# A change to a kernel

A Trainium2 kernel in Tile. Each change is traced through the code before it is run; then its result is given, and at the end why.

## The inputs

From the reference program:

~~~python
D_MODEL = 1024
BATCH = 1
SEQ = 2048
DEPTH = 1
DEC_BATCH = 8
DEC_SEQ = 4
PAST_LEN = 512
PAGE_SIZE = 128
MIX_WIDTH = D_MODEL
DIFF_WIDTH = MIX_WIDTH // 2
RET_WIDTH = MIX_WIDTH - DIFF_WIDTH
DIFF_V_DIM = 128
N_DIFF_HEADS = DIFF_WIDTH // DIFF_V_DIM
DIFF_QK_DIM = DIFF_V_DIM // 2
ROT_DIM = DIFF_QK_DIM // 4
ROPE_THETA = 500000.0
RET_V_DIM = 128
N_RET_HEADS = RET_WIDTH // RET_V_DIM
RET_QK_DIM = RET_V_DIM // 2
RET_THETA = 10000.0
RET_CHUNK = 128
Q_BLOCK = 128
D_FF = -(-8 * D_MODEL // (3 * 256)) * 256
NORM_EPS = 1e-6
SUBLN_EPS = 1e-5
SPLIT_SIZES = (
    N_DIFF_HEADS * 2 * DIFF_QK_DIM,
    N_DIFF_HEADS * 2 * DIFF_QK_DIM,
    N_DIFF_HEADS * DIFF_V_DIM,
    N_RET_HEADS * RET_QK_DIM,
    N_RET_HEADS * RET_QK_DIM,
    N_RET_HEADS * RET_V_DIM,
    RET_WIDTH,
)
IN_WIDTH = sum(SPLIT_SIZES)
SPLIT_POINTS = tuple(int(s) for s in np.cumsum(SPLIT_SIZES)[:-1])
kernel_name = 'hymba_diffattn_retnet_step'
_drawn_inputs = setup_inputs
def setup_inputs(seed: int = 0) -> dict:
    key = jax.random.key(seed)
    ks = jax.random.split(key, 16)
    n_pages = PAST_LEN // PAGE_SIZE
    n_used = DEC_BATCH * n_pages
    n_phys = n_used + max(1, n_used // 4)
    def normal(k, shape, scale):
        return jax.random.normal(k, shape, jnp.float32) * scale
    page_table = jax.random.permutation(ks[0], n_phys)[:n_used].reshape(DEC_BATCH, n_pages).astype(jnp.int32)
    return {
        'x_prompt': normal(ks[1], (BATCH, SEQ, D_MODEL), 1.0),
        'x_sample': normal(ks[2], (DEC_BATCH, DEC_SEQ, D_MODEL), 1.0),
        'cache_diff_k': normal(ks[3], (DEPTH, n_phys, PAGE_SIZE, N_DIFF_HEADS, 2, DIFF_QK_DIM), 1.0),
        'cache_diff_v': normal(ks[4], (DEPTH, n_phys, PAGE_SIZE, N_DIFF_HEADS, DIFF_V_DIM), 1.0),
        'state_ret': normal(ks[5], (DEPTH, DEC_BATCH, N_RET_HEADS, RET_QK_DIM, RET_V_DIM), 0.5),
        'page_table': page_table,
        'norm_mix_g': 1.0 + normal(ks[6], (DEPTH, D_MODEL), 0.02),
        'w_in': normal(ks[7], (DEPTH, D_MODEL, IN_WIDTH), D_MODEL ** -0.5),
        'diff_lambda': normal(ks[8], (DEPTH, 4, DIFF_QK_DIM), 0.1),
        'diff_subln_g': 1.0 + normal(ks[9], (DEPTH, DIFF_V_DIM), 0.02),
        'w_out': normal(ks[10], (DEPTH, MIX_WIDTH, D_MODEL), MIX_WIDTH ** -0.5),
        'norm_ffn_g': 1.0 + normal(ks[11], (DEPTH, D_MODEL), 0.02),
        'w_ffn_in': normal(ks[12], (DEPTH, D_MODEL, 2 * D_FF), D_MODEL ** -0.5),
        'w_ffn_out': normal(ks[13], (DEPTH, D_FF, D_MODEL), D_FF ** -0.5),
        'norm_final_g': 1.0 + normal(ks[14], (D_MODEL,), 0.02),
    }
def setup_inputs(seed=0):
    import zlib
    import numpy as np
    out = dict(_drawn_inputs(seed))
    spreads = {}
    factors = {'diff_subln_g': 4.954, 'norm_ffn_g': 4.475, 'norm_final_g': 2.864}
    for name, (base, spread) in spreads.items():
        noise = np.random.default_rng([zlib.crc32(name.encode()), seed]).standard_normal(out[name].shape)
        drawn = base * np.exp(spread * noise) if base else spread * noise
        out[name] = __import__('jax').numpy.asarray(drawn.astype(out[name].dtype))
    for name, factor in factors.items():
        out[name] = (out[name] * factor).astype(out[name].dtype)
    return out
~~~

## The kernel

This version passes the check below. Parts that the changes do not touch are left out, as marked.

~~~python
import math
from contextlib import ExitStack
from itertools import chain
import numpy as np
import concourse.bacc as bacc
import concourse.bass as bass
import concourse.tile as tile
from concourse import mybir
from concourse.bass_utils import run_bass_kernel_spmd
F32 = mybir.dt.float32
F32R = mybir.dt.float32r
BF16 = mybir.dt.bfloat16
# ... lines 13 to 15 left out
AX = mybir.AxisListType
PSUM = bass.MemoryType.PSUM
DRAM = bass.MemoryType.DRAM
P = 128
S = 2048
DB = 8
DT = 4
NS = DB * DT
T = S + NS
D = 1024
KT = D // P
NQ = S // P
NH = 4
DFF = 2816
NF = DFF // P
PAST = 512
NPG = PAST // P
EPS = 1e-6
SUB_EPS = 1e-5
LAM_INIT = 0.8 - 0.6 * math.exp(-0.3 * 0)
QK_SCALE = 0.125
def bc(ap, axis, shape):
    return ap.unsqueeze(axis).broadcast_to(shape)
class Step:
    def __init__(self, nc, tc, a):
        self.nc, self.tc, self.a = nc, tc, a
    def run(self):
        tc = self.tc
        with (
            tc.tile_pool(name="dram", bufs=1, space=DRAM) as dram,
            tc.tile_pool(name="const", bufs=1) as const,
        ):
            self.qk_d = [dram.tile([2, NH, 2, 2, 64, 512], F32R, name=f"qk_d{g}") for g in range(4)]
            self.cat_d = dram.tile([T, D], F32, name="cat_d")
            self.v_d = dram.tile([S, NH * P], F32, name="v_d")
            self.x2_d = dram.tile([T, D], F32, name="x2_d")
# ... lines 52 to 61 stand in the diff
            self.gate_s = kp.tile([NS, 512], F32, name="gate_s")
            self.rv_s = kp.tile([NS, 512], F32, name="rv_s")
            self.projection()
            self.mixer(keep)
            self.ffn()
    def constants(self, pool):
        nc, a = self.nc, self.a
        def load(name, shape, dt=F32):
            t = pool.tile(shape, dt, name=name)
            nc.gpsimd.dma_start(t, a[name])
            return t
        self.ident = load("ident", [P, P])
        self.identb = load("identb", [P, P], BF16)
# ... lines 75 to 92 stand in the diff
    def rsqrt_mean(self, out, ss, n, eps, eng=None):
        nc = self.nc
        w = out.shape[-1]
        (eng or nc.vector).tensor_scalar(out, ss, 1.0 / n, eps, ALU.mult, ALU.add)
        nc.gpsimd.tensor_tensor(out, out, self.half[: out.shape[0], :w], ALU.pow)
    def split(self, hi, lo, src):
        nc = self.nc
        nc.scalar.copy(hi, src)
        nc.vector.tensor_tensor(lo, src, hi.bitcast(F32), ALU.subtract)
    def rope(self, out, x, t, m, off, width, units):
        nc, rp = self.nc, self.rope_t
        hw = width // 2
        tmp = self.rows.tile([P, units, width], F32, tag="rtmp", name="rtmp", bufs=1)
        cos = rp[:m, t, off : off + width]
        sin = rp[:m, t, off + width : off + 2 * width]
        nc.vector.tensor_tensor(
            tmp[:m, :, :hw], x[:, :, hw:width], bc(sin[:, :hw], 1, [m, units, hw]), ALU.mult
        )
        nc.vector.tensor_tensor(
            tmp[:m, :, hw:], x[:, :, :hw], bc(sin[:, hw:], 1, [m, units, hw]), ALU.mult
        )
        nc.vector.tensor_tensor(
            out[:, :, :width], x[:, :, :width], bc(cos, 1, [m, units, width]), ALU.mult
        )
        nc.vector.tensor_tensor(out[:, :, :width], out[:, :, :width], tmp[:m], ALU.add)
    def projection(self):
        nc, tc, a = self.nc, self.tc, self.a
        order = (1, 2, 0, 3, 5, 4)
        with (
            tc.tile_pool(reuse_waits="tile", name="pa", bufs=1) as pa,
            tc.tile_pool(reuse_waits="tile", name="px", bufs=1) as px,
            tc.tile_pool(reuse_waits="tile", name="pw", bufs=1) as pw,
            tc.tile_pool(reuse_waits="tile", name="rows", bufs=2) as rows,
            tc.tile_pool(reuse_waits="tile", name="early", bufs=2, side="right") as early,
            tc.tile_pool(reuse_waits="tile", name="ps", bufs=1, space=PSUM) as ps,
        ):
            self.rows, self.ps, self.early = rows, ps, early
# ... lines 130 to 138 left out
            for g in range(4):
                tiles = [4 * g + i for i in range(4)] + ([NQ] if g == 0 else [])
# ... lines 141 to 149 left out
                for kp in range(KT // 2):
# ... lines 151 to 154 left out
                    for j in range(2):
                        gk = gmix[:, 2 * kp + j : 2 * kp + j + 1]
                        nc.scalar.activation(h[:, j], xr[:, j], AF.Copy, scale=gk)
                        nc.vector.scalar_tensor_tensor(
                            l[:, j], xr[:, j], gk, h[:, j].bitcast(F32), ALU.mult, ALU.subtract
                        )
                    xh.append(h)
                    xl.append(l)
                    load_w(order[0], kp)
                if g == 0:
# ... lines 165 to 167 left out
                    nc.vector.tensor_tensor(xsr, xsr, bc(gmix, 2, [P, KT, NS]), ALU.mult)
# ... lines 169 to 172 left out
                for i, t in enumerate(tiles):
# ... lines 174 to 179 left out
                n = len(tiles)
                self.rsqrt_mean(rstd[:, :n], ss[:, :n], D, EPS)
                nc.vector.tensor_scalar(rstd8[:, :n], rstd[:, :n], QK_SCALE, None, ALU.mult)
                rqk, gate = {}, {}
                for bi, b in enumerate(order):
# ... lines 185 to 187 left out
                    for i, t in enumerate(tiles):
                        m = NS if t == NQ else P
                        z = ps.tile([P, 512], F32, tag="z", name="z", bufs=3)
# ... lines 191 to 228 left out
    def fold(self, pool, z, n):
# ... lines 230 to 232 left out
        nc.vector.tensor_tensor(zs, z[:NS, :n], zs, ALU.add)
        return zs
    def put_qk(self, b, t, m, z, scale):
        nc, a, rows, ps = self.nc, self.a, self.rows, self.ps
# ... lines 237 to 243 left out
        tp = ps.tile([P, NH, P], F32, tag="tp", name="tp", bufs=2)
# ... lines 245 to 255 left out
        if j == 3:
            for sp, src in ((0, self.qk_hi), (1, self.qk_lo)):
                for mp in range(2):
                    nc.gpsimd.dma_start(
                        self.qk_d[t // 4][b, :, mp, sp].rearrange("h d t -> d h t"),
                        src[64 * mp : 64 * mp + 64],
                    )
    def rope_in_place(self, x, t, m):
# ... lines 264 to 266 left out
        nc.vector.tensor_tensor(tmp[:m, :, :8], x[:, :, 8:16], bc(sin[:, :8], 1, [m, 8, 8]), ALU.mult)
        nc.vector.tensor_tensor(tmp[:m, :, 8:], x[:, :, :8], bc(sin[:, 8:], 1, [m, 8, 8]), ALU.mult)
        nc.vector.tensor_tensor(x[:, :, :16], x[:, :, :16], bc(cos, 1, [m, 8, 16]), ALU.mult)
        nc.vector.tensor_tensor(x[:, :, :16], x[:, :, :16], tmp[:m], ALU.add)
    def put_v(self, t, m, z, scale):
        nc, a = self.nc, self.a
        if t == NQ:
            nc.scalar.activation(self.vs, z[:m], AF.Copy, scale=scale)
            nc.sync.dma_start(a["v_sample"], self.vs)
# ... lines 276 to 280 left out
    def gated_out(self, m, o, gt, dst):
# ... lines 282 to 287 left out
        cat = rows.tile([P, 512], F32, tag="rcat", name="rcat", bufs=2)
        for h in range(NH):
            c = slice(P * h, P * h + P)
            nc.vector.scalar_tensor_tensor(
                cat[:m, c], o[:m, h, :], ss[:m, h : h + 1], gt[:m, c], ALU.mult, ALU.mult
            )
        nc.sync.dma_start(dst, cat[:m])
    def retention(self, t, rot, gt, rv):
        nc, a, rows, ps = self.nc, self.a, self.rows, self.ps
        flat = rot.rearrange("p u d -> p (u d)")
        tp = ps.tile([P, 4, P], F32, tag="tp", name="tp", bufs=2)
# ... lines 299 to 302 left out
        sm = rows.tile([P, NH, P], F32, tag="sm", name="sm", bufs=2)
        ops = []
        for e in range(2):
            r = slice(64 * e, 64 * e + 64)
            sp = ps.tile([P, 2, P], F32, tag="r", name="sp", bufs=3)
            for j in range(2):
                nc.tensor.matmul(sp[:, j, :], rt[r, 2 + j, :], rt[r, j, :], start=True, stop=True)
            nc.vector.tensor_tensor(sm[:, e::2, :], sp, self.rmask[:, e::2, :], ALU.mult)
        for e in range(2):
            r = slice(64 * e, 64 * e + 64)
            op = ps.tile([P, 2, P], F32, tag="r", name="op", bufs=3)
            for j in range(2):
                h = 2 * j + e
                nc.tensor.matmul(
                    op[:, j, :], sm[:, h, :], rv[:, P * h : P * h + P], start=True, stop=self.state is None
# ... lines 318 to 320 left out
            ops.append(op)
        kd = rows.tile([P, NH, 64], F32, tag="kd", name="kd", bufs=2)
        nc.vector.tensor_tensor(kd, rot[:, 4:, :], bc(self.rdec[:, 4:8], 2, [P, NH, 64]), ALU.mult)
        up = ps.tile([P, 2, P], F32, tag="r", name="up", bufs=3)
# ... lines 325 to 327 left out
        st = rows.tile([P, 2, P], F32, tag="state", name="state", bufs=2)
        for j in range(2):
            if self.state is None:
                nc.vector.tensor_copy(st[:, j, :], up[:, j, :])
            else:
                nc.vector.scalar_tensor_tensor(
                    st[:, j, :], self.state[:, j, :], self.rdec[:, 8 + j : 9 + j], up[:, j, :], ALU.mult, ALU.add
                )
        self.state = st
        if t == NQ - 1:
            nc.sync.dma_start(a["ret_prompt"].rearrange("(j p) e -> p j e", p=P), st)
        o = rows.tile([P, NH, P], F32, tag="ro", name="ro", bufs=2)
        for e in range(2):
            nc.vector.tensor_tensor(
                o[:, e::2, :], ops[e], bc(self.rdec[:, e:4:2], 2, [P, 2, P]), ALU.mult
            )
        self.gated_out(P, o, gt, self.cat_d[P * t : P * t + P, 512:])
    def sample_retention(self, pool, ps):
# ... lines 346 to 362 left out
        tp = ps.tile([P, 8, NS], F32, tag="t", name="stp")
# ... lines 364 to 368 left out
        sp = ps.tile([NS, NH, NS], F32, tag="t", name="ssp")
        for h in range(NH):
            nc.tensor.matmul(sp[:, h, :], rt[:64, 4 + h, :], rt[:64, h, :], start=True, stop=True)
        sm = pool.tile([NS, NH, NS], F32, name="ssm")
        nc.vector.tensor_tensor(sm, sp, smask, ALU.mult)
        qm = pool.tile([P, NH, 4, NS], F32, name="sqm")
        for h in range(NH):
            nc.vector.tensor_tensor(qm[:, h], bm, bc(rt[:, h, :], 1, [P, 4, NS]), ALU.mult)
        yield -1.7
        op = ps.tile([NS, NH, P], F32, tag="z", name="sop")
        for h in range(NH):
            nc.tensor.matmul(op[:, h, :], sm[:, h, :], rv[:m, P * h : P * h + P], start=True, stop=False)
# ... lines 381 to 384 left out
        nc.vector.tensor_tensor(o[:m], op, bc(sdec[:, 0:4], 2, [m, NH, P]), ALU.mult)
# ... lines 386 to 388 left out
        nc.vector.tensor_tensor(
# ... lines 390 to 392 left out
            ALU.mult,
        )
        for j in range(4):
            km = pool.tile([NS, NH, 2, 64], F32, tag="skm", name="skm", bufs=1)
            for c in range(2):
                nc.vector.tensor_scalar(
                    km[:, :, c, :], kd[:, :, c, :], bmr[:, 2 * j + c : 2 * j + c + 1], None, ALU.mult
                )
            up = ps.tile([P, NH, P], F32, tag="z", name="sup")
# ... lines 402 to 409 left out
            for h in range(NH):
                nc.vector.scalar_tensor_tensor(
                    sr[:, j, h, :], sr[:, j, h, :], float(self.gamma[h] ** DT), up[:, h, :], ALU.mult, ALU.add
# ... lines 413 to 415 left out
    def decode(self, dc, ps):
        nc, a = self.nc, self.a
        pt = dc.tile([P, DB * NPG], I32, name="pt")
        nc.sync.dma_start(pt, a["pages"].partition_broadcast(P))
# ... lines 420 to 423 left out
        nc.vector.tensor_scalar(ptf, ptf, float(P), piota, ALU.mult, ALU.add)
# ... lines 425 to 433 left out
        nc.vector.scalar_tensor_tensor(coef, dsel[:, 1:2], self.neglam, dsel[:, 0:1], ALU.mult, ALU.add)
# ... lines 435 to 452 left out
        for half in range(2):
            bs = slice(4 * half, 4 * half + 4)
            sn = ps.tile([P, 512], F32, tag="t", name="dsn")
# ... lines 456 to 463 left out
            sm = dc.tile([P, NS], F32, tag="dsm", name="dsm", bufs=1)
            nc.vector.tensor_tensor(sm, sn[:, :NS], dmask[:, half, :], ALU.add)
            sp = ps.tile([P, NPG, P], F32, tag="z", name="dsp")
# ... lines 467 to 478 left out
            mx = dc.tile([P, 2], F32, tag="dmx", name="dmx", bufs=1)
            nc.vector.tensor_reduce(mx[:, 0:1], sp, AX.XY, ALU.max, negate=True)
            nc.vector.tensor_reduce(mx[:, 1:2], sm, AX.X, ALU.max, negate=True)
            yield -0.1
            mn = dc.tile([P, 1], F32, tag="dmn", name="dmn", bufs=1)
            nc.vector.tensor_tensor(mn, mx[:, 0:1], mx[:, 1:2], ALU.min)
            pr = dc.tile([P, PAST + NS], F32, tag="dpr", name="dpr", bufs=1)
            sums = dc.tile([P, 2], F32, tag="dsum", name="dsum", bufs=1)
            nc.scalar.activation(
                pr[:, :PAST], sp.rearrange("p g t -> p (g t)"), AF.Exp, bias=mn, accum_out=sums[:, 0:1]
            )
            nc.scalar.activation(pr[:, PAST:], sm, AF.Exp, bias=mn, accum_out=sums[:, 1:2])
            yield -0.1
            k = dc.tile([P, 1], F32, tag="dk", name="dk", bufs=1)
            nc.vector.tensor_tensor(k, sums[:, 0:1], sums[:, 1:2], ALU.add)
            nc.vector.reciprocal(k, k)
            nc.vector.tensor_tensor(k, k, coef, ALU.mult)
            nc.vector.tensor_scalar(pr, pr, k, None, ALU.mult)
            yield -0.1
            at = dc.tile([P, NPG, P], F32, tag="dat", name="dat", bufs=1)
            atn = dc.tile([NS, P], F32, tag="datn", name="datn", bufs=1)
            tp = ps.tile([P, NPG, P], F32, tag="t", name="dtp")
            for j in range(NPG):
                nc.tensor.matmul(tp[:, j, :], pr[:, P * j : P * j + P], comb, start=True, stop=True)
            tn = ps.tile([NS, P], F32, tag="t", name="dtn")
            nc.tensor.matmul(tn, pr[:, PAST:], comb, start=True, stop=True)
            nc.scalar.copy(at, tp)
            nc.vector.tensor_copy(atn, tn)
            yield -0.1
            op = ps.tile([P, NH, P], F32, tag="z", name="dop")
            nc.tensor.matmul(op.rearrange("p h e -> p (h e)"), atn, self.vs, start=True, stop=False)
            for i in range(4):
                r = slice(32 * i, 32 * i + 32)
                for j in range(NPG):
                    vg = page("vcache", 4 * half + i, j)
                    nc.tensor.matmul(
                        op[r].rearrange("p h e -> p (h e)"), at[:, j, r], vg, start=False, stop=j == NPG - 1
# ... lines 516 to 518 left out
            nc.vector.tensor_scalar(od, op[:, 0, :], dsel[:, 2:3], None, ALU.mult)
            for h in range(1, NH):
                nc.vector.scalar_tensor_tensor(od, op[:, h, :], dsel[:, 2 + h : 3 + h], od, ALU.mult, ALU.add)
            ss = dc.tile([P, 1], F32, tag="dss", name="dss", bufs=1)
            junk = dc.tile([P, P], F32, tag="djunk", name="djunk", bufs=1)
            nc.scalar.activation(junk, od, AF.Square, accum_out=ss)
            yield -0.1
            self.rsqrt_mean(ss, ss, P, SUB_EPS, nc.gpsimd)
            yield -0.1
            oc = dc.tile([P, P], F32, tag="doc", name="doc", bufs=2)
            nc.vector.scalar_tensor_tensor(oc, od, ss, self.gsub, ALU.mult, ALU.mult)
            for i in range(4):
                t0 = S + DT * (4 * half + i)
                for h in range(NH):
                    nc.sync.dma_start(
                        self.cat_d[t0 : t0 + DT, P * h : P * h + P],
                        oc[32 * i + DT * h : 32 * i + DT * h + DT, :],
                    )
            yield -0.1
# ... lines 538 to 628 stand in the diff
        self.parts += [(st, 0, cut)] + ([(st, cut, nb)] if cut < nb else [])
    def flush(self):
# ... lines 631 to 645 stand in the diff
        nch = (nk + 1023) // 1024
        mx = aw.tile([P, 2], F32, tag="mx", name="mx", bufs=4)
        chunks = []
        for c in range(nch):
            w = min(1024, nk - 1024 * c)
            sp = ps.tile([P, 1024], F32, tag="s", name="sp", bufs=2)
            for o in range(0, w, 512):
                n = min(512, w - o)
                nn = 256 if n == 128 else n
                k = ks[2 * c + o // 512][:, mp, :nn]
                last = c == nch - 1 and o + 512 >= w
                nc.tensor.matmul(sp[:, o : o + nn], q[:, 2 * mp, sl], k, start=True, stop=False)
                if last:
                    nc.tensor.matmul(sp[:, w - P : w], self.identb, self.maskb, start=False, stop=False)
                nc.tensor.matmul(sp[:, o : o + nn], q[:, 2 * mp + 1, sl], k, start=False, stop=True)
            nc.vector.tensor_reduce(mx[:, c : c + 1], sp[:, :w], AX.X, ALU.max, negate=True)
            chunks.append((sp, w))
        mn = mx[:, 0:1]
        if nch > 1:
            mn = aw.tile([P, 1], F32, tag="mn", name="mn", bufs=4)
            nc.vector.tensor_tensor(mn, mx[:, 0:1], mx[:, 1:2], ALU.min)
        st["mx"] = (chunks, mn)
    def exps(self, st, mp):
        nc, aw = self.nc, self.aw
        chunks, mn = st["mx"]
        ptiles = []
        for c, (sp, w) in enumerate(chunks):
            p = aw.tile([P, 1024], F32, tag=f"p{mp}", name=f"p{mp}", bufs=(5, 3)[mp])
            nc.scalar.activation(
                p[:, :w], sp[:, :w], AF.Exp, bias=mn, accum_out=st["sum"][:, 2 * c + mp : 2 * c + mp + 1]
            )
            ptiles.append((p, w))
        st["p"].append(ptiles)
    def combine(self, st):
        nc, aw = self.nc, self.aw
        nk = P * (st["i"] + 1)
        s4 = st["sum"]
# ... lines 683 to 691 stand in the diff
        st["r"] = r
    def turns(self, st, lo, hi):
        nc, aw = self.nc, self.aw
        pt, ats = st["p"][0], []
        for b0 in range(lo, hi, 4):
            nb = min(4, hi - b0)
            tp = self.psc.tile([P, 4, P], F32, tag="t", name="atp", bufs=2)
# ... lines 699 to 710 stand in the diff
            self.nc.tensor.matmul(
                st["o"],
                ats[(b - lo) // 4][:, (b - lo) % 4, :],
                vs[b // 4][:, b % 4, :],
                start=b == 0,
                stop=b == st["i"],
            )
        if hi == st["i"] + 1 and hi > lo:
            self.finish(st)
# ... lines 720 to 726 stand in the diff
        nc, a = self.nc, self.a
        self.gf = cw.tile([P, D], F32, name="gf")
        nc.sync.dma_start(self.gf, a["gffn"].partition_broadcast(P))
        self.woh, self.wol = [], []
        for k in range(KT):
            wr = cr.tile([P, D], F32, tag="cat", name="wor", bufs=2)
            nc.sync.dma_start(wr, a["w_out"][:, k, :])
            h = cw.tile([P, D], F32R, name=f"woh{k}")
            l = cw.tile([P, D], F32R, name=f"wol{k}")
            yield -0.1
            self.split(h, l, wr)
            self.woh.append(h)
            self.wol.append(l)
    def turn(self, ps, src, m, q, hi, lo):
        nc = self.nc
        tp = ps.tile([P, 4, P], F32, tag="t", name="ctp", bufs=2)
        for j in range(4):
# ... lines 744 to 750 stand in the diff
        tiles = list(tiles)
        def load(t):
            m = NS if t == NQ else P
            cat = cr.tile([P, D], F32, tag="cat", name="cat", bufs=2)
            nc.sync.dma_start(cat[:m], self.cat_d[P * t : P * t + m, :])
            x = cr.tile([P, D], F32, tag="xres", name="xres", bufs=2)
            nc.sync.dma_start(x[:m], a["xr"][P * t : P * t + m, :])
            loaded[t] = (cat, x)
        def prepare(t):
            m = NS if t == NQ else P
            if t == NQ:
                both = cr.tile([P, KT, 2, NS], F32R, tag="chi", name="both_s", bufs=bufs)
                hi, lo = both[:, :, 0], both[:, :, 1]
            else:
                both = None
                hi = cr.tile([P, KT, P], F32R, tag="chi", name="chi", bufs=bufs)
                lo = cr.tile([P, KT, P], F32R, tag="clo", name="clo", bufs=bufs)
            for q in range(2):
                self.turn(ps, loaded[t][0], m, q, hi, lo)
            turned[t] = (both, hi, lo)
        def finish(t, xn):
            m = NS if t == NQ else P
            hi = cr.tile([P, KT, P], F32R, tag="xhi", name="xhi", bufs=1)
            lo = cr.tile([P, KT, P], F32R, tag="xlo", name="xlo", bufs=1)
            for q in range(2):
                self.turn(ps, xn, m, q, hi, lo)
            g = min(t // 4, 3)
            c = P * t - 512 * g
            for s, src in ((0, hi), (1, lo)):
                nc.gpsimd.dma_start(self.x2t_d[g][s, :, :, c : c + m], src[:, :, :m])
        def norm(t):
            cat = loaded[t][0]
            ss = cr.tile([P, NH], F32, tag="nss", name="nss", bufs=2)
            junk = cr.tile([P, P], F32, tag="njunk", name="njunk", bufs=1)
# ... lines 785 to 789 left out
            def scale():
                for h in range(NH):
                    c = slice(P * h, P * h + P)
                    nc.vector.scalar_tensor_tensor(
                        cat[:, c], cat[:, c], ss[:, h : h + 1], self.gsub, ALU.mult, ALU.mult
# ... lines 795 to 797 left out
            self.then.append(square)
            if bufs > 1:
                self.flush()
            return scale
        def stats(t, x):
            m = NS if t == NQ else P
            nc.gpsimd.dma_start(self.x2_d[P * t : P * t + m, :], x[:m])
            ss = cr.tile([P, 1], F32, tag="css", name="css", bufs=2)
            xn = cr.tile([P, D], F32, tag="xn", name="xn", bufs=1)
# ... lines 807 to 809 left out
            def scale():
                nc.vector.scalar_tensor_tensor(xn[:m], x[:m], ss[:m], self.gf[:m], ALU.mult, ALU.mult)
                return t, xn
            self.then.append(square)
            if bufs > 1:
                self.flush()
            return scale
        load(tiles[0])
        scale = norm(tiles[0])
        yield -0.1
        yield -0.1
        if scale:
            scale()
        prepare(tiles[0])
        yield -1.0
        for idx, t in enumerate(tiles):
            m = NS if t == NQ else P
            mm = 2 * NS if t == NQ else P
            more = tiles[idx + 1] if idx + 1 < len(tiles) else None
            if more is not None:
                load(more)
# ... lines 831 to 837 stand in the diff
                    if t == NQ:
                        lhs = both[:, k].rearrange("p c q -> p (c q)")
                        nc.tensor.matmul(z[:mm], lhs, wh, start=k == 0, stop=False)
                        nc.tensor.matmul(z[:mm], lhs, wl, start=False, stop=k == KT - 1)
                    else:
                        nc.tensor.matmul(z, hi[:, k], wh, start=k == 0, stop=False)
                        nc.tensor.matmul(z, lo[:, k], wh, start=False, stop=False)
                        nc.tensor.matmul(z, hi[:, k], wl, start=False, stop=k == KT - 1)
                    if more is not None and k == 3:
                        if n == 0:
                            scale = norm(more)
                        elif scale:
                            scale()
                    if n == 0 and k == 1 and after:
                        after = after()
                    if n == 0 and k == 5 and after:
                        finish(*after)
# ... lines 855 to 860 left out
                nc.vector.tensor_tensor(x[:m, c], z[:m], x[:m, c], ALU.add)
                if t == NQ:
                    nc.vector.tensor_tensor(x[:m, c], z[m:mm], x[:m, c], ALU.add)
                if n == 0:
                    yield 0.67
                elif more is not None and bufs > 1:
                    prepare(more)
            after = stats(t, x)
            if more is not None and bufs == 1:
                prepare(more)
            yield -1.7
        yield -0.1
        after = after()
        yield -0.1
        finish(*after)
        yield -1.0
    def ffn(self):
        tc = self.tc
# ... lines 879 to 887 stand in the diff
                    self.ffn_out(g, fo, hts)
    def ffn_in(self, g):
        nc, a, fx, fw, ps = self.nc, self.a, self.fx, self.fw, self.psf
        t0 = 512 * g
        nt = T - t0 if g == 3 else 512
        cut = [(0, 512)] if nt == 512 else [(0, nt // 2), (nt // 2, nt)]
        xs = [[], []]
        for kp in range(4):
            for s in range(2):
                x = fx.tile([P, 2, 544], F32R, tag=f"fx{s}{kp}", name=f"fx{s}{kp}", bufs=1)
                nc.gpsimd.dma_start(x[:, :, :nt], self.x2t_d[g][s, :, 2 * kp : 2 * kp + 2, :])
                xs[s].append(x)
        hts = []
        for f in range(NF):
            gu = []
            for s in range(2):
                wr = fw.tile([P, KT, P], F32, tag="fwr", name="fwr", bufs=3)
                nc.sync.dma_start(wr, a["w_ffn_in"][f, s])
                wh = fw.tile([P, KT, P], F32R, tag="fwh", name="fwh", bufs=3)
                wl = fw.tile([P, KT, P], F32R, tag="fwl", name="fwl", bufs=3)
                self.split(wh, wl, wr)
                pss = [ps.tile([P, 512], F32, tag="ps", name="fps") for _ in cut]
                for k in range(KT):
                    xh, xl, j = xs[0][k // 2], xs[1][k // 2], k % 2
                    for w, x, first, last in (
                        (wh, xh, k == 0, False),
                        (wh, xl, False, False),
                        (wl, xh, False, k == KT - 1),
                    ):
# ... lines 917 to 923 stand in the diff
                nc.vector.tensor_tensor(ht[:, c0:c1], up[:, : c1 - c0], sg[:, : c1 - c0], ALU.mult)
            hts.append(ht)
        return hts
    def ffn_out(self, g, fo, hts):
        nc, a, ps = self.nc, self.a, self.psf
        t0 = 512 * g
        sample = g == 3
        gfin = fo.tile([P, D], F32, name="gfin")
        nc.sync.dma_start(gfin, a["gfin"].partition_broadcast(P))
        tiles = [(i, P) for i in range(4)] + ([(4, NS)] if sample else [])
        x3 = []
        for i, m in tiles:
            x = fo.tile([P, D], F32, tag="x3", name="x3", bufs=5)
            nc.sync.dma_start(x[:m], self.x2_d[t0 + P * i : t0 + P * i + m, :])
            x3.append(x)
        for n in range(2):
            c = slice(512 * n, 512 * n + 512)
            outs = [ps.tile([P, 512], F32, tag="ps", name="fps") for _ in tiles]
            for f in range(NF):
# ... lines 943 to 953 left out
                for o, (i, m) in zip(outs, tiles):
# ... lines 955 to 963 left out
            for o, x, (i, m) in zip(outs, x3, tiles):
                nc.vector.tensor_tensor(x[:m, c], o[:m], x[:m, c], ALU.add)
                if m == NS:
                    nc.vector.tensor_tensor(x[:m, c], o[m : 2 * m], x[:m, c], ALU.add)
        for x, (i, m) in zip(x3, tiles):
# ... lines 969 to 972 left out
            nc.vector.scalar_tensor_tensor(y[:m], x[:m], ss[:m], gfin[:m], ALU.mult, ALU.mult)
            r0 = t0 + P * i
            dst = a["y_sample"] if r0 == S else a["y_prompt"][r0 : r0 + m, :]
            nc.sync.dma_start(dst, y[:m])
class _Fill:
    def __init__(self, gen):
        self.gen, self.credit = gen, 0.0
    def slot(self, budget):
        self.credit = min(self.credit + budget, 2.0 * budget)
        while self.credit > 0:
            cost = next(self.gen, None)
            if cost is None:
                return
            self.credit -= abs(cost)
            if cost < 0:
                return
    def finish(self, flush):
        for _ in self.gen:
            flush()
        flush()
class _Tag:
    def __init__(self, pool, bufs):
        self.pool, self.bufs = pool, bufs
    def tile(self, shape, dt, tag, name):
        return self.pool.tile(shape, dt, tag=tag, name=name, bufs=self.bufs[tag])
# ... lines 998 to 1053 left out
def kernel(**inputs):
# ... lines 1055 to 1068 left out
    arrays["lamb"] = v["diff_lambda"][0]
# ... lines 1070 to 1114 left out
~~~

## The check

Each version is built for the chip and then run in the instruction-level simulator with its race detector on. The run must end, and the outputs must be finite and agree with the reference within bounds. A version can fail by a data race, a semaphore race, a deadlock, NaN or inf, wrong values, a read of memory that it has not written, or a refusal by the build. The simulator fills memory that was never written with NaN and refuses most reads of bytes that still belong to an earlier tile. Tile gives a tile its slot at its first write; tiles of one tag take their slots in the order in which the code first writes them, while other ready work may be reordered; a deadlock over slots is found when the kernel is built.

## Change 1, to the kernel above

~~~diff
--- before.py
+++ after.py
@@ -52,10 +52,10 @@
             self.x2t_d = [
                 dram.tile([2, P, KT, 512 + (NS if g == 3 else 0)], F32R, name=f"x2t_d{g}") for g in range(4)
             ]
-            self.constants(const)
             self.qs_t = const.tile([P, NH, NS], F32, name="qs_t")
             self.ks_t = const.tile([P, NH, NS], F32, name="ks_t")
             self.vs = const.tile([NS, NH * P], F32, name="vs")
+            self.constants(const)
             keep = tc.tile_pool(name="keep", bufs=1)
             kp = keep.__enter__()
             self.rot_s = kp.tile([NS, 8, 64], F32, name="rot_s")
@@ -75,18 +75,18 @@
         self.maskb = load("maskb", [P, P], BF16)
         self.half = pool.tile([P, 8], F32, name="half")
         nc.vector.memset(self.half, -0.5)
-        lamb = pool.tile([P, 4, 64], F32, name="lamb")
-        nc.gpsimd.dma_start(lamb, a["lamb"].partition_broadcast(P))
-        pr = pool.tile([P, 2, 64], F32, name="lampr")
-        for j in range(2):
-            nc.vector.tensor_tensor(pr[:, j], lamb[:, 2 * j], lamb[:, 2 * j + 1], ALU.mult)
-        sm = pool.tile([P, 2], F32, name="lamsm")
-        nc.vector.tensor_reduce(sm, pr, AX.X, ALU.add)
-        ex = pool.tile([P, 2], F32, name="lamex")
-        nc.scalar.activation(ex, sm, AF.Exp)
         self.neglam = pool.tile([P, 1], F32, name="neglam")
-        nc.vector.tensor_tensor(self.neglam, ex[:, 1:2], ex[:, 0:1], ALU.subtract)
-        nc.vector.tensor_scalar(self.neglam, self.neglam, LAM_INIT, None, ALU.subtract)
+        with self.tc.tile_pool(reuse_waits="tile", name="lam", bufs=1) as lam:
+            lamb = lam.tile([P, 4, 64], F32, name="lamb")
+            nc.gpsimd.dma_start(lamb, a["lamb"].partition_broadcast(P))
+            for j in range(2):
+                nc.vector.tensor_tensor(lamb[:, j], lamb[:, 2 * j], lamb[:, 2 * j + 1], ALU.mult)
+            sm = lam.tile([P, 2], F32, name="lamsm")
+            nc.vector.tensor_reduce(sm, lamb[:, 0:2], AX.X, ALU.add)
+            ex = lam.tile([P, 2], F32, name="lamex")
+            nc.scalar.activation(ex, sm, AF.Exp)
+            nc.vector.tensor_tensor(self.neglam, ex[:, 1:2], ex[:, 0:1], ALU.subtract)
+            nc.vector.tensor_scalar(self.neglam, self.neglam, LAM_INIT, None, ALU.subtract)
         self.gsub = pool.tile([P, P], F32, name="gsub")
         nc.gpsimd.dma_start(self.gsub, a["gsub"].partition_broadcast(P))
         nc.vector.tensor_scalar(self.gsub, self.gsub, 1.0 - LAM_INIT, None, ALU.mult)
@@ -538,91 +538,107 @@
     def mixer(self, keep):
         tc = self.tc
         ordered = {mybir.EngineType.PE, mybir.EngineType.Activation, mybir.EngineType.DVE}
-        with ExitStack() as left, ExitStack() as right, ExitStack() as crs:
+        with ExitStack() as left, ExitStack() as right:
             psc = left.enter_context(tc.tile_pool(reuse_waits="tile", name="psc", bufs=2, space=PSUM))
             for key, space in (("av", None), ("aq", None), ("aw", None), ("psa", PSUM)):
                 kw = {"space": space} if space else {}
                 pool = tc.tile_pool(reuse_waits="tile", name=key, bufs=2, side="right", **kw)
                 setattr(self, key, right.enter_context(pool))
             self.psc = psc
-            self.parts, self.prev, self.then = [], None, []
+            self.parts, self.ready, self.prev, self.then = [], [], None, []
             with tc.manual_schedule(engines=ordered):
                 with tc.tile_pool(reuse_waits="tile", name="sret", bufs=1) as sret:
                     tag = _Tag(psc, {"z": 1, "t": 2})
                     fill = _Fill(chain(self.sample_retention(sret, tag), self.decode(sret, tag)))
-                    self.attend(0, 8, fill, 72.0, 2)
+                    self.plan([(0, 8), (8, 12), (12, 16)])
+                    self.attend(fill, 72.0, 2)
                     fill.finish(self.flush)
                 keep.__exit__(None, None, None)
                 cw = left.enter_context(tc.tile_pool(reuse_waits="tile", name="cw", bufs=1))
-                cr = crs.enter_context(tc.tile_pool(reuse_waits="tile", name="cr", bufs=1))
+                cr = left.enter_context(tc.tile_pool(reuse_waits="tile", name="cr", bufs=1))
                 fill = _Fill(chain(self.load_w_out(cw, cr), self.out_rows(cr, psc, [NQ, 0, 1, 2, 3, 4], 1)))
-                self.attend(8, 12, fill, 72.0)
+                self.attend(fill, 72.0)
                 fill = _Fill(chain(fill.gen, self.out_rows(cr, psc, range(5, 12), 1)))
-                self.attend(12, 16, fill, 90.0)
-                self.drain()
+                self.attend(fill, 90.0)
+                self.drain(fill)
                 fill.finish(self.flush)
             right.close()
-            crs.close()
-            with (
-                tc.tile_pool(reuse_waits="tile", name="ct", bufs=1) as ct,
-                tc.tile_pool(reuse_waits="tile", name="pst", bufs=1, space=PSUM, side="right") as pst,
-            ):
-                _Fill(self.out_rows(ct, pst, range(12, 16), 2)).finish(self.flush)
-    def load_head(self, lo, hi, h):
-        nc, aq = self.nc, self.aq
-        ks, vs, qs = [], [], []
-        def keys(c):
-            k = aq.tile([P, 2, 512], F32R, tag="kst", name="kst", bufs=8)
-            nc.gpsimd.dma_start(
-                k, self.qk_d[c][1, h].rearrange("m s d t -> (s d) m t")
-            )
-            ks.append(k)
+            with tc.tile_pool(reuse_waits="tile", name="pst", bufs=1, space=PSUM, side="right") as pst:
+                _Fill(self.out_rows(cr, psc, range(12, 16), 1, pst)).finish(self.flush)
+    def load_k(self, b):
+        hd = self.blocks[b]
+        for c in range(hd["hi"] // 4):
+            k = self.aq.tile([P, 2, 512], F32R, tag="kst", name="kst", bufs=8)
+            self.nc.gpsimd.dma_start(k, self.qk_d[c][1, hd["h"]].rearrange("m s d t -> (s d) m t"))
+            hd["k"].append(k)
+    def load_v(self, b, last):
+        hd = self.blocks[b]
+        h = hd["h"]
+        for c in range(len(hd["v"]), min(last, hd["hi"] // 4)):
             v = self.av.tile([P, 4, P], F32, tag="vv", name="vv", bufs=6)
-            nc.sync.dma_start(
+            self.nc.sync.dma_start(
                 v, self.v_d.rearrange("(n p) c -> p n c", p=P)[:, 4 * c : 4 * c + 4, P * h : P * h + P]
             )
-            vs.append(v)
-        keys(0)
-        for u in range((hi - lo) // 2):
-            q = self.av.tile([P, 4, 256], F32R, tag="qd", name="qd", bufs=3)
-            t0 = P * lo + 256 * u
-            for s in range(2):
-                nc.gpsimd.dma_start(
-                    q[64 * s : 64 * s + 64],
-                    self.qk_d[t0 // 512][0, h].rearrange("m c d t -> d (m c) t")[:, :, t0 % 512 : t0 % 512 + 256],
-                )
-            qs.append(q)
-            if u == 1:
-                for c in range(1, hi // 4):
-                    keys(c)
-        return ks, vs, qs
-    def attend(self, lo, hi, fill, cost, lag=0):
-        units = [(h, i) for h in range(NH) for i in range(lo, hi)]
-        nxt = self.load_head(lo, hi, 0)
-        for n, (h, i) in enumerate(units):
-            if i == lo:
-                head = nxt
-                if h + 1 < NH:
-                    nxt = self.load_head(lo, hi, h + 1)
-            st = {"i": i, "h": h, "q": (i - lo) // 2, "head": head, "p": [], "mx": []}
-            st["sum"] = self.aw.tile([P, 4], F32, tag="sum", name="sum", bufs=4)
+            hd["v"].append(v)
+    def load_q(self):
+        if not self.q_todo:
+            return
+        hd, t0 = self.q_todo.pop(0)
+        q = self.av.tile([P, 4, 256], F32R, tag="qd", name="qd", bufs=3)
+        for s in range(2):
+            self.nc.gpsimd.dma_start(
+                q[64 * s : 64 * s + 64],
+                self.qk_d[t0 // 512][0, hd["h"]].rearrange("m c d t -> d (m c) t")[:, :, t0 % 512 : t0 % 512 + 256],
+            )
+        hd["q"].append(q)
+    def plan(self, spans):
+        self.blocks = [
+            {"lo": lo, "hi": hi, "h": h, "k": [], "v": [], "q": []} for lo, hi in spans for h in range(NH)
+        ]
+        self.q_todo = [(hd, P * t) for hd in self.blocks for t in range(hd["lo"], hd["hi"], 2)]
+        self.block = 0
+        self.load_k(0)
+        self.load_q()
+        self.load_v(0, 3)
+    def attend(self, fill, cost, lag=0):
+        lo, hi = self.blocks[self.block]["lo"], self.blocks[self.block]["hi"]
+        units = [(b, i) for b in range(self.block, self.block + NH) for i in range(lo, hi)]
+        self.block += NH
+        for b, i in units:
+            head = self.blocks[b]
+            j = i - lo
+            if j % 2 == 0:
+                self.load_q()
+            if j == 2:
+                self.load_v(b, 4)
+                if b + 1 < len(self.blocks):
+                    self.load_k(b + 1)
+                    self.load_v(b + 1, 3 if hi - lo == 8 or hi == 12 and b + 1 < self.block else 2)
+            st = {"i": i, "h": head["h"], "q": j // 2, "head": head, "p": [], "mx": []}
+            st["sum"] = self.aw.tile([P, 4], F32, tag="sum", name="sum", bufs=6)
             for mp in range(2):
                 self.scores(st, mp)
                 if mp == 0 and self.prev:
                     self.combine(self.prev)
                 if len(self.parts) > lag + 2:
-                    part = self.parts.pop(0)
-                    self.values(*part, self.turns(*part))
-                part = self.parts.pop(0) if len(self.parts) > lag else None
-                ats = self.turns(*part) if part else None
-                fill.slot(cost / (2 * len(units)))
+                    self.turn_part()
+                if len(self.parts) > lag:
+                    self.turn_part()
                 self.exps(st, mp)
-                self.flush()
+                self.value_parts()
                 if mp == 0 and self.prev:
                     self.push(self.prev)
-                if part:
-                    self.values(*part, ats)
+                fill.slot(cost / (2 * len(units)))
+                self.flush()
             self.prev = st
+    def turn_part(self):
+        if len(self.ready) > 1:
+            self.values(*self.ready.pop(0))
+        part = self.parts.pop(0)
+        self.ready.append((*part, self.turns(*part)))
+    def value_parts(self, keep=1):
+        while len(self.ready) > keep:
+            self.values(*self.ready.pop(0))
     def push(self, st):
         nb = st["i"] + 1
         cut = min(nb, (nb + 7) // 8 * 4)
@@ -631,15 +647,21 @@
         todo, self.then = self.then, []
         for f in todo:
             f()
-    def drain(self):
+    def drain(self, fill):
         self.combine(self.prev)
         self.push(self.prev)
-        for part in self.parts:
-            self.values(*part, self.turns(*part))
+        while self.parts:
+            fill.slot(1.0)
+            self.flush()
+            self.turn_part()
+            self.value_parts()
+        fill.slot(1.0)
+        self.flush()
+        self.value_parts(0)
     def scores(self, st, mp):
         nc, aw, ps = self.nc, self.aw, self.psa
         i = st["i"]
-        ks, _, qs = st["head"]
+        ks, qs = st["head"]["k"], st["head"]["q"]
         q = qs[st["q"]]
         nk = P * (i + 1)
         sl = slice(P * (i % 2), P * (i % 2) + P)
@@ -683,9 +705,9 @@
         sm = s4[:, 0:2]
         if nk > 1024:
             nc.vector.tensor_tensor(sm, sm, s4[:, 2:4], ALU.add)
-        r = aw.tile([P, 2], F32, tag="rs", name="rs", bufs=3)
+        r = aw.tile([P, 2], F32, tag="rs", name="rs", bufs=6)
         nc.vector.reciprocal(r, sm)
-        c = aw.tile([P, 1], F32, tag="cs", name="cs", bufs=3)
+        c = aw.tile([P, 1], F32, tag="cs", name="cs", bufs=4)
         nc.vector.scalar_tensor_tensor(c, sm[:, 0:1], r[:, 1:2], self.neglam, ALU.mult, ALU.mult)
         for (p0, w), (p1, _) in zip(*st["p"]):
             nc.vector.scalar_tensor_tensor(p0[:, :w], p1[:, :w], c, p0[:, :w], ALU.mult, ALU.add)
@@ -699,12 +721,12 @@
             for j in range(nb):
                 b = b0 + j
                 nc.tensor.transpose(tp[:, j, :], pt[b // 8][0][:, P * (b % 8) : P * (b % 8) + P], self.ident)
-            at = aw.tile([P, 4, P], F32, tag="at", name="at", bufs=3)
+            at = aw.tile([P, 4, P], F32, tag="at", name="at", bufs=4)
             nc.scalar.copy(at[:, :nb], tp[:, :nb])
             ats.append(at)
         return ats
     def values(self, st, lo, hi, ats):
-        vs = st["head"][1]
+        vs = st["head"]["v"]
         if lo == 0:
             st["o"] = self.psa.tile([P, P], F32, tag="o", name="op", bufs=1)
         for b in range(lo, hi):
@@ -720,7 +742,7 @@
     def finish(self, st):
         nc, aw = self.nc, self.aw
         h, i = st["h"], st["i"]
-        o = aw.tile([P, P], F32, tag="os", name="os", bufs=4)
+        o = aw.tile([P, P], F32, tag="os", name="os", bufs=3)
         nc.scalar.activation(o, st["o"], AF.Copy, scale=st["r"][:, 0:1])
         nc.scalar.dma_start(self.cat_d[P * i : P * i + P, P * h : P * h + P], o)
     def load_w_out(self, cw, cr):
@@ -744,7 +766,7 @@
             c = P * (4 * q + j)
             nc.tensor.transpose(tp[:, j, :m], src[:m, c : c + P], self.ident[:m, :m])
         self.split(hi[:, 4 * q : 4 * q + 4, :m], lo[:, 4 * q : 4 * q + 4, :m], tp[:, :, :m])
-    def out_rows(self, cr, ps, tiles, bufs):
+    def out_rows(self, cr, ps, tiles, bufs, zps=None):
         nc, a = self.nc, self.a
         loaded, turned = {}, {}
         after = None
@@ -831,7 +853,7 @@
             both, hi, lo = turned.pop(t)
             x = loaded.pop(t)[1]
             for n in range(2):
-                z = ps.tile([P, 512], F32, tag="z", name="cz", bufs=2 * bufs - 1)
+                z = (zps or ps).tile([P, 512], F32, tag="z", name="cz", bufs=3 if zps else 1)
                 c = slice(512 * n, 512 * n + 512)
                 for k in range(KT):
                     wh, wl = self.woh[k][:, c], self.wol[k][:, c]
@@ -879,9 +901,10 @@
         with (
             tc.tile_pool(reuse_waits="tile", name="fw", bufs=2, side="right") as fw,
             tc.tile_pool(reuse_waits="tile", name="fx", bufs=1, side="right") as fx,
+            tc.tile_pool(reuse_waits="tile", name="fh", bufs=1, side="right") as fh,
             tc.tile_pool(reuse_waits="tile", name="psf", bufs=8, space=PSUM) as ps,
         ):
-            self.fx, self.fw, self.psf = fx, fw, ps
+            self.fx, self.fh, self.fw, self.psf = fx, fh, fw, ps
             for g in range(4):
                 hts = self.ffn_in(g)
                 with tc.tile_pool(reuse_waits="tile", name="fo", bufs=2) as fo:
@@ -917,7 +940,7 @@
                         for pt, (c0, c1) in zip(pss, cut):
                             nc.tensor.matmul(pt[:, : c1 - c0], w[:, k], x[:, j, c0:c1], start=first, stop=last)
                 gu.append(pss)
-            ht = fx.tile([P, 544], F32, tag=f"ht{f}", name=f"ht{f}", bufs=1)
+            ht = self.fh.tile([P, 544], F32, tag=f"ht{f}", name=f"ht{f}", bufs=1)
             for gp, up, (c0, c1) in zip(gu[0], gu[1], cut):
                 sg = fw.tile([P, 512], F32, tag="sg", name="sg", bufs=2)
                 nc.scalar.activation(sg[:, : c1 - c0], gp[:, : c1 - c0], AF.Silu)
~~~

### Trace

**Step 1, inventory.**
- `run`: `constants(const)` now follows the `qs_t`, `ks_t`, `vs` calls.
- `constants`: `lamb`, `lamsm`, `lamex` move to a short pool `lam`; `lampr` goes, its products land in `lamb`.
- `mixer`: `cr` lives in `left`. The last rows use `cr`, `psc` and a three-slot `pst`.
- Loads: `load_k`, `load_v`, `load_q`, `plan` replace `load_head` (tags `kst` 8, `vv` 6, `qd` 3).
- `attend`: a `ready` list delays `values`; `fill.slot` follows `exps`.
- `drain` interleaves fill work.
- Slots: `sum` 6, `rs` 6, `cs` 4, `at` 4, `os` 3.
- `out_rows`: `zps` chooses the pool of `z`.
- `ffn`: `ht` moves to `fh`.

**Step 2, lambda.** Does the in-place product destroy an operand still needed? j=0 writes plane 0 from planes 0 and 1. j=1 writes plane 1 from planes 2 and 3. Plane 1 was consumed at j=0, and the exact overlap at j=0 keeps one address per element. `lamb[:, 0:2]` then holds both products. `neglam` belongs to `const` and outlives `lam`. The later `gsub` belongs to `const` too, so it takes no bytes of `lam`.

**Step 3, SBUF in the second and third spans.** Tiny tiles are counted at 32 bytes.
- `const`: 512+256+256+32+32+512+512+512+2048 = 4672.
- `cw`: 17 × 4096 = 69632.
- `cr`: `cat` and `xres` 16384; `chi`, `clo`, `xhi`, `xlo`, `xn` 20480; `njunk` 512; `nss`, `css` 128; total 37504.
- Right side: `kst` 32768, `vv` 12288, `qd` 12288, `p0` 20480, `p1` 12288, `at` 8192, `os` 1536, small tags 768; total 100608.

The sum is 212416. The Trainium skill's SBUF page gives 224 KiB less 16 KiB of scratch, or about 212800, leaving about 400. The old version counts 212288: the right side grows 1728 and `const` shrinks 1600. A hidden tile in lines 785 to 789 or 807 to 809 would narrow this margin. In span one the same net 128 bytes is added under a `sret` total that cannot be formed.

**Step 4, K and Q slots.** Blocks 0–3 have 2 K chunks, 4–7 have 3, 8–11 have 4. `load_k(b + 1)` comes at `j == 2`, when the scores of block b−1 are all earlier on PE. The largest live sum is 4+4 = 8, equal to the slots. `plan` loads one Q; each even `j` loads the next. Block 0, j=0 loads the Q for j=2; j=6 loads block 1's first. Thus `qs[st["q"]]` always exists, with two live of three. At the end the empty `q_todo` returns.

**Step 5, V index.** Does block 8 read chunk 2 before it is appended? Block 7 gives it only two, since `b + 1 < self.block` is 8 < 8. Unit 12 has nb=13 and cut=8. It is pushed at the end of unit 13, mp 0. Unit 13, mp 1 turns (0,8). Unit 14 first runs `load_v(b, 4)`, which appends chunks 2 and 3, then turns (8,13), whose `values` runs at mp 1. The extra turn needs more than two parts, and here there are exactly two. Blocks 4–7 get all three chunks in advance: block 4 through `hi - lo == 8`, the others through `hi == 12`. No index error arises.

**Step 6, V slots.** In the last span, block b at j=2 loads its chunks 2 and 3, then two of block b+1. The last part of block b−1, (8,16), has `values` traced at unit 13, mp 1. Live is then 4+2 = 6, exactly the slots. Block 3 asks for 2+2+3 = 7 with block 2, but block 2's release needs none of the new loads, so the seventh only waits. The sync engine is not among the `ordered` engines.

**Step 7, lag from span one into span two.** In span one, two-part units alternate the list: 3 → turn 2 → push 4 → turn 3. At unit 8 of block 4, `lag` is 0: 3 → 2 → 1 in one mp. With two ready entries, `turn_part` runs one `values` first. Each part holds at most two `at` tiles, so one ready part plus the new one takes 4 of 4.

`p0` in span one with one-part units: n−3, n−2, n−1 and n are 4 of 5. In long units after the first, both parts of n−2 are turned before `exps` of n, giving 2+2 = 4; at unit 8 of block 4 unit 6's second part is not yet turned, and the count is 1+1+2 = 4. `p1` is released by `combine` before mp 1. `rs` reaches about 4 of 6. `st["o"]`, one slot, is used FIFO, and `finish` precedes the next `lo == 0`.

**Step 8, PSUM.** `s` takes 4 banks, `o` 1, `t` 2, `z` 1: eight. After `right.close()`, `psc` has 3 and `pst` 3. In the visible decode code the `t` tiles are evacuated before the next yield, so moving the slot traps none. Attention never uses `z`.

**Step 9, deferred squares.** Can `scale` precede `square`? `slot` is still followed by `flush` in `attend`, and in `drain` too. The yield of 0.67 does not itself return from `slot`; lines 855 to 860 may hold more yields and are left out. Order inside the generator is unchanged for fills. For rows 12–15 with `bufs` 1 the immediate flush is skipped, but `finish(self.flush)` flushes at every yield: `norm` at n=0, k=3, then the 0.67 yield, then `scale` at n=1.

**Step 10, rows through DRAM.** Could `load(11)` be traced before head 3 of row 11 is stored? That unit is pushed at unit 12 of block 8, and its last part has `values` by unit 13, mp 1. The fill holding rows 5 onward must pass three opening negative yields and five of −1.7 before `load(11)`, so at least eight slots; the store comes within four or five. Rows 12–15 are read after `value_parts(0)`.

**Step 11, last rows.** `cr` is kept, so `cat` and `xres` turn over in two slots. The load of t+2 waits for `after()` of t, which does not need that load. `chi` is rewritten only after tile t's matmuls. `left` closes after `pst`, in stack order.

**Step 12, FFN.** `fh` and `fx` share the old bytes between them; `self.fh` is set before `ffn_in`.

**Step 13, weighing.** No fault was found. The riskiest new access is `vs[b // 4]` for unit 12 of blocks 8–11, closed by `self.load_v(b, 4)` at `j == 2`. The remaining doubt is space, about 400 bytes by this count, with hidden lines and the `sret` phase unseen. The forecast is a pass; a space refusal would be the likeliest failure.

Verdict before the run: it passes the check (chance of passing: 79 in 100).

### Result

The version passed the check.

## Why change 1 passed

A near version deadlocked:

~~~text
DeadlockException: Deadlock detected!
Tile vv_6157 (needed by I-6158, InstDMACopy from kernel.py::577) is waiting for a slot of tag 'vv' (without tag= or offset=, a tile's tag is its name) of pool 'av' (bufs=6); all of that tag's slots are held by vv_5134, vv_5144, vv_5154, vv_5164, vv_5667, vv_5677.
Tile wor_7347 (needed by I-7348, InstDMACopy from kernel.py::741) is waiting for a slot of tag 'cat' of pool 'cr' (bufs=2); all of that tag's slots are held by wor_7255, wor_7303.
[cut]
~~~

From that version to this one (the hunks that bear on the fault; 5 others are left out):

~~~diff
--- before.py
+++ after.py
@@ -692,7 +706,7 @@
         if nk > 1024:
             nc.vector.tensor_tensor(sm, sm, s4[:, 2:4], ALU.add)
-        r = aw.tile([P, 2], F32, tag="rs", name="rs", bufs=3)
+        r = aw.tile([P, 2], F32, tag="rs", name="rs", bufs=6)
         nc.vector.reciprocal(r, sm)
-        c = aw.tile([P, 1], F32, tag="cs", name="cs", bufs=3)
+        c = aw.tile([P, 1], F32, tag="cs", name="cs", bufs=4)
         nc.vector.scalar_tensor_tensor(c, sm[:, 0:1], r[:, 1:2], self.neglam, ALU.mult, ALU.mult)
         for (p0, w), (p1, _) in zip(*st["p"]):
~~~

The easiest break is the `rs` tag. `r` lives from `combine` to `finish`, and the delayed `values` lengthens that life.

With lag 2, unit 3 turns unit 0's part but leaves it in `ready`. At unit 4 `combine` makes unit 3's `r` while those of units 0, 1 and 2 are live: four. With three slots, `nc.vector.reciprocal(r, sm)` waits for unit 0's `finish`. That comes in `value_parts` of unit 4's second half, behind `exps(st, mp)` on the ordered scalar engine. That `exps` needs the `mn` of a `scores` whose vector work stands behind the reciprocal. The cycle is closed. `bufs=6` keeps it open.

The message fits. Span one has two V chunks per head: vv_5134 to vv_5164 are likely heads 0 and 1, vv_5667 and vv_5677 head 2, and vv_6157 head 3. Head 0 never finishes, so the vv and wor waits are likely followers. The cut message does not print `rs`. The earlier kernel was safe because it ran `values` in the same half, so three sufficed. The rule comes from the code's engine order and Tile's slots.

On a chip. No chip run of this version is shown, and a pass in the simulator leaves that open.

The trace in hindsight. The forecast was right. Step 7 decides it: "`rs` reaches about 4 of 6" recounts to exactly four at unit 4, one more than the old three. It gave no derivation, did not say that three would close a cycle, and step 13 ranked `vs[b // 4]` as riskiest instead. The V index count (unit 13 turns (0,8), `load_v(b, 4)` at unit 14) recounts correctly, as does the peak of six V slots. Steps 3, 8, 9 and 10 partly rest on left-out lines. The pass settles the space doubt and the unseen `sret` total for the build. The near run does not test the new K, V and Q load order by itself.

To carry over. When a consumer is delayed by a queue under a fixed engine order, recount for every per-unit tile, small ones included, how many are live when the next is first written, and check whether its release stands behind work that needs that write. Treat a big tile named in a deadlock message as possibly only a follower.
